# A change to a kernel

A Trainium2 kernel in Tile for eight cores. Each change is traced through the code before it is run; then its result is given, and at the end why.

## The inputs

From the reference program:

~~~python
D_MODEL = 1024
BATCH = 1
SEQ = 2048
DEPTH = 1
N_MIXERS = 2
N_POOL_LAYERS = (DEPTH + N_MIXERS - 1) // N_MIXERS
N_LRU_LAYERS = DEPTH // N_MIXERS
N_META = 16
POOL_WINDOWS = (2, 4, 8, 16)
N_POOL_GROUPS = len(POOL_WINDOWS)
POOL_GROUP = D_MODEL // N_POOL_GROUPS
LRU_WIDTH = D_MODEL
LRU_HEADS = 4
LRU_HEAD_DIM = LRU_WIDTH // LRU_HEADS
LRU_C = 8.0
CONV_WIDTH = 4
CONV_LEFT = 1
N_DIRS = 2
N_EXPERTS = 16
CAPACITY_FACTOR = 2
D_EXPERT = 2048
RMS_EPS = 1e-6
kernel_name = "hybrid_pool_rglru_ec_moe_encoder"
_drawn_inputs = setup_float32
def setup_float32(seed: int = 0) -> dict:
    key = jax.random.key(0)
    ks = jax.random.split(key, 20)
    f32 = jnp.float32
    nrm = lambda k, s: jax.random.normal(k, s, f32)
    R, H, hd = LRU_WIDTH, LRU_HEADS, LRU_HEAD_DIM
    a8 = jax.random.uniform(ks[12], (N_LRU_LAYERS, N_DIRS, R), f32, 0.9, 0.999)
    s = a8 ** (1.0 / LRU_C)
    lam = jnp.log(s) - jnp.log1p(-s)
    return {
        "x": nrm(ks[0], (BATCH, SEQ, D_MODEL)),
        "meta_tokens": nrm(ks[1], (N_META, D_MODEL)),
        "norm_mix": 1.0 + 0.02 * nrm(ks[2], (DEPTH, D_MODEL)),
        "norm_ffn": 1.0 + 0.02 * nrm(ks[3], (DEPTH, D_MODEL)),
        "norm_final": 1.0 + 0.02 * nrm(ks[4], (D_MODEL,)),
        "pool_w": nrm(ks[5], (N_POOL_LAYERS, N_POOL_GROUPS, POOL_GROUP, POOL_GROUP)) * POOL_GROUP ** -0.5,
        "pool_scale": 1.0 + 0.02 * nrm(ks[6], (N_POOL_LAYERS, D_MODEL)),
        "lru_w_in": nrm(ks[7], (N_LRU_LAYERS, D_MODEL, 2 * R)) * D_MODEL ** -0.5,
        "lru_conv_w": nrm(ks[8], (N_LRU_LAYERS, CONV_WIDTH, R)) * CONV_WIDTH ** -0.5,
        "lru_conv_b": 0.01 * nrm(ks[9], (N_LRU_LAYERS, R)),
        "lru_w_gates": nrm(ks[10], (N_LRU_LAYERS, N_DIRS, 2, H, hd, hd)) * hd ** -0.5,
        "lru_b_gates": 0.01 * nrm(ks[11], (N_LRU_LAYERS, N_DIRS, 2, H, hd)),
        "lru_lambda": lam,
        "lru_w_out": nrm(ks[13], (N_LRU_LAYERS, R, D_MODEL)) * R ** -0.5,
        "router_w": nrm(ks[14], (DEPTH, D_MODEL, N_EXPERTS)) * D_MODEL ** -0.5,
        "moe_w_gate": nrm(ks[15], (DEPTH, N_EXPERTS, D_MODEL, D_EXPERT)) * D_MODEL ** -0.5,
        "moe_w_up": nrm(ks[16], (DEPTH, N_EXPERTS, D_MODEL, D_EXPERT)) * D_MODEL ** -0.5,
        "moe_w_down": nrm(ks[17], (DEPTH, N_EXPERTS, D_EXPERT, D_MODEL)) * D_EXPERT ** -0.5,
    }
def setup_float32(seed=0):
    import zlib
    import numpy as np
    out = dict(_drawn_inputs(seed))
    spreads = {}
    factors = {'meta_tokens': 6.924,
     'norm_mix': 3.501,
     'norm_ffn': 4.969,
     'norm_final': 2.862,
     'pool_scale': 3.45}
    for name, (base, spread) in spreads.items():
        noise = np.random.default_rng([zlib.crc32(name.encode()), seed]).standard_normal(out[name].shape)
        drawn = base * np.exp(spread * noise) if base else spread * noise
        out[name] = __import__('jax').numpy.asarray(drawn.astype(out[name].dtype))
    for name, factor in factors.items():
        out[name] = (out[name] * factor).astype(out[name].dtype)
    return out
def setup_inputs():
    return {k: jnp.asarray(v).astype(jnp.bfloat16) for k, v in setup_float32(0).items()}
~~~

## The kernel

This version passes the check below.

~~~python
import numpy as np
import ml_dtypes
import concourse.bass as bass
import concourse.expressions as ex
from concourse import mybir
from concourse.replica_groups import CoreAddress, get_dma_mask_from_physical, logical_to_physical_core_id
ACT = mybir.ActivationFunctionType
ALU = mybir.AluOpType
F32, BF16, FP16, I32 = mybir.dt.float32, mybir.dt.bfloat16, mybir.dt.float16, mybir.dt.int32
AX = mybir.AxisListType
D, T, TL, CAP = 1024, 2064, 258, 258
KX = (112, 96, 96)
J0, J1 = (0, 59, 155), (120, 216, 258)
OFF = (0, 120, 277)
NB = 380
SEGS = ((0, 0, 120, True), (1, 59, 120, False), (1, 120, 216, True), (2, 155, 216, False), (2, 216, 258, True))
WINS = (2, 4, 8, 16)
GROUPS = [list(range(8))]
NPASS = 7
KEY_LO, KEY_HI = -104.0, 0.5
EPS = 1e-6
NRING, NPRE = 12, 4
CH = (256, 256, 256, 256)
def input_shard_spec():
    c = ("core_a", "core_b", "hbm")
    return {
        "moe_w_gate": (None, c, None, None),
        "moe_w_up": (None, c, None, None),
        "moe_w_down": (None, c, None, None),
    }
def _band_table():
    tab = np.zeros((8, 112, 5, NB), np.float32)
    for r in range(8):
        s = min(max(258 * r - 24, 0), 1760)
        for k in range(3):
            tout = 258 * r + np.arange(J0[k], J1[k])
            tin = np.full(112, -1000)
            tin[:96] = 16 + s + 96 * k + np.arange(96)
            if k == 0:
                tin[96:] = np.arange(16)
            eq = (tin[:, None] == tout[None]).astype(np.float32)
            cols = slice(OFF[k], OFF[k] + J1[k] - J0[k])
            tab[r, :, 4, cols] = eq
            for g, w in enumerate(WINS):
                lo = np.clip(tout - w // 2, 0, T)
                hi = np.clip(tout + w - w // 2, 0, T)
                band = (tin[:, None] >= lo) & (tin[:, None] < hi)
                tab[r, :, g, cols] = band / (hi - lo).astype(np.float32)[None] - eq
    return tab.astype(ml_dtypes.bfloat16)
C_ID, C_JM, C_J1, C_TRI, C_IOTA, C_V, C_END = 0, 128, 144, 145, 231, 317, 365
def _const_table():
    c = np.zeros((128, C_END), np.float32)
    c[:, C_ID:C_ID + 128] = np.eye(128)
    p = np.arange(128)
    c[p, C_JM + p % 16] = 1.0
    c[:, C_J1] = p % 16 + 1
    q = np.arange(86)
    c[:, C_TRI:C_TRI + 86] = (p[:, None] < q[None]).astype(np.float32) - 1.0
    c[:, C_IOTA:C_IOTA + 86] = q[None]
    t = 258 * (np.arange(24) // 3)[None] + 3 * p[:, None] + (np.arange(24) % 3)[None]
    v = np.stack([t // 16, t % 16], -1).astype(np.float32)
    c[:, C_V:C_V + 48] = v.reshape(128, 48)
    return c
def kernel(tc, ins, outs):
    nc = tc.nc
    out = outs[0]
    band_d = nc.inline_tensor(_band_table().reshape(8, 112, 5 * NB), name="bandtab")
    const_d = nc.inline_tensor(_const_table(), name="consttab")
    pid = nc.sync.partition_id()
    s0 = ex.smin(ex.smax(pid * 258 - 24, 0), 1760)
    SYNC = mybir.DependencyInfo(mybir.DependencyClass.Sync, mybir.DependencyReason.DATA)
    def after(inst, *others):
        for o in others:
            tc.add_manual_dep(inst.ins, o.ins.name, SYNC, reason="order")
    from contextlib import ExitStack
    with ExitStack() as es:
        dram = es.enter_context(tc.tile_pool(name="dram", bufs=1, space=bass.MemoryType.DRAM))
        cst = es.enter_context(tc.sbuf_pool(name="cst", bufs=1))
        wring = es.enter_context(tc.sbuf_pool(name="wring", bufs=NRING))
        sel = es.enter_context(tc.sbuf_pool(name="sel", bufs=1))
        big = es.enter_context(tc.sbuf_pool(name="big", bufs=1))
        big2 = es.enter_context(tc.sbuf_pool(name="big2", bufs=2))
        rot = es.enter_context(tc.sbuf_pool(name="rot", bufs=2))
        psm = es.enter_context(tc.psum_pool(name="psm", bufs=4))
        pst = es.enter_context(tc.psum_pool(name="pst", bufs=2))
        pss = es.enter_context(tc.psum_pool(name="pss", bufs=2))
        def mmtile(name):
            return psm.tile([128, 512], F32, name=name, tag="mm")
        def smtile(name):
            return pss.tile([128, 512], F32, name=name, tag="sm")
        def ring(name):
            return wring.tile([128, 4128], BF16, name=name, tag="w")
        r0, r1, r2, r3 = [ring(f"pre{i}") for i in range(NPRE)]
        H = r0[0:112, 0:3072].rearrange("p (k d) -> p k d", k=3)
        band = r1[0:112, 0:5 * NB].rearrange("p (g j) -> p g j", g=5)
        GS = r1[0:112, 5 * NB:9 * NB].rearrange("p (g j) -> p g j", g=4)
        h1T = r2[:, 0:2064].rearrange("p (c j) -> p c j", c=8)
        sqT = r2[:, 2064:4128].rearrange("p (c j) -> p c j", c=8)
        pT = r3[:, 0:2064].rearrange("p (c j) -> p c j", c=8)
        xT = r3[:, 2064:4128].rearrange("p (c j) -> p c j", c=8)
        onesb = cst.tile([128, 128], BF16, name="onesb")
        nc.vector.memset(onesb[:], 1.0)
        epst = cst.tile([128, 1], F32, name="epst")
        nc.vector.memset(epst[:], EPS)
        ssq = sel.tile([128, 3], F32, name="ssq")
        rstd = sel.tile([128, 3], F32, name="rstd")
        nc.vector.memset(ssq[:], 1024.0)
        nc.scalar.activation(out=rstd[:, 0:1], in_=epst[:], func=ACT.Ln)
        g24 = cst.tile([24, 128], BF16, name="g24")
        nc.scalar.dma_start(out=H[96:112, 0, :], in_=ins["meta_tokens"][:, :])
        for k in range(3):
            nc.sync.dma_start(out=H[0:96, k, :], in_=ins["x"][0][bass.ds(s0 + 96 * k, 96), :])
        ct = cst.tile([128, C_END], F32, name="ct")
        nc.scalar.dma_start(out=ct[:], in_=const_d[:, :])
        nc.sync.dma_start(out=r1[0:112, 0:5 * NB], in_=band_d[bass.ds(pid, 1), :, :].rearrange("o p f -> (o p) f"))
        for i, nm in enumerate(("norm_mix", "norm_ffn", "pool_scale")):
            nc.gpsimd.dma_start(out=g24[8 * i:8 * i + 8, :], in_=ins[nm][0].rearrange("(k p) -> k p", p=128))
        rw = cst.tile([128, 8, 16], BF16, name="rw")
        nc.gpsimd.dma_start(out=rw[:], in_=ins["router_w"][0].rearrange("(k p) e -> p k e", p=128))
        wp = cst.tile([128, 8, 256], BF16, name="wp")
        last_load = nc.sync.dma_start(out=wp[:], in_=ins["pool_w"][0].rearrange("g (c p) d -> p (g c) d", p=128))
        gfb = cst.tile([128, D], BF16, name="gfb")
        nc.sync.dma_start(out=gfb[:], in_=ins["norm_final"][:].rearrange("(o d) -> o d", o=1).broadcast_to([128, D]))
        pw = mmtile("pw")
        for _ in range(36):
            nc.tensor.matmul(pw[:, 0:128], lhsT=onesb[:], rhs=onesb[:], start=True, stop=True)
        nload = [0]
        late = []
        def load_w(e):
            wg, wu, wd = [], [], []
            def one(nm, src, shape_k, lst):
                t = ring(nm)
                tv = t[:, 0:4096].rearrange("p (k f) -> p k f", k=shape_k)
                dm = nc.sync.dma_start(out=tv, in_=src)
                nload[0] += 1
                if nload[0] > NRING - NPRE:
                    after(dm, *late)
                lst.append(tv)
            for fc in range(4):
                for nm, lst in (("moe_w_gate", wg), ("moe_w_up", wu)):
                    one(f"{nm}{e}{fc}", ins[nm][0, e].rearrange("(k p) f -> p k f", p=128)[:, :, fc * 512:(fc + 1) * 512], 8, lst)
                    yield
            for fc in range(4):
                one(f"wd{e}{fc}", ins["moe_w_down"][0, e].rearrange("(k p) d -> p k d", p=128)[:, fc * 4:(fc + 1) * 4, :], 4, wd)
                yield
            W.append((wg, wu, wd))
        W = []
        lw0 = load_w(0)
        for _ in range(NRING - NPRE):
            next(lw0)
        junk, junk2 = r0[:, 3072:4096], r2[:, 0:1024]
        nc.scalar.activation(out=junk[0:112, :], in_=H[0:112, 0, :], func=ACT.Square, accum_out=ssq[0:112, 0:1])
        nc.vector.scalar_tensor_tensor(out=junk2[0:96, :], in0=H[0:96, 1, :], scalar=1.0, in1=H[0:96, 1, :], op0=ALU.mult, op1=ALU.mult, accum_out=ssq[0:96, 1:2])
        nc.scalar.activation(out=junk[0:96, 0:640], in_=H[0:96, 2, 0:640], func=ACT.Square, accum_out=ssq[0:96, 2:3])
        ssx = sel.tile([128, 1], F32, name="ssx")
        nc.vector.scalar_tensor_tensor(out=junk2[0:96, 0:384], in0=H[0:96, 2, 640:1024], scalar=1.0, in1=H[0:96, 2, 640:1024], op0=ALU.mult, op1=ALU.mult, accum_out=ssx[0:96, :])
        nc.vector.tensor_tensor(out=ssq[0:96, 2:3], in0=ssq[0:96, 2:3], in1=ssx[0:96, :], op=ALU.add)
        nc.scalar.activation(out=rstd[:], in_=ssq[:], func=ACT.Ln, scale=1.0 / D, bias=epst[:])
        nc.scalar.activation(out=rstd[:], in_=rstd[:], func=ACT.Exp, scale=-0.5)
        for k in range(3):
            cs = slice(OFF[k], OFF[k] + J1[k] - J0[k])
            nc.vector.tensor_scalar(out=GS[0:KX[k], :, cs], in0=band[0:KX[k], 0:4, cs], scalar1=rstd[0:KX[k], k:k + 1], scalar2=None, op0=ALU.mult)
        identb = cst.tile([128, 128], BF16, name="identb")
        nc.vector.tensor_copy(out=identb[:], in_=ct[:, C_ID:C_ID + 128])
        identf = ct[:, C_ID:C_ID + 128]
        gT = pst.tile([128, 24], BF16, name="gT", tag="tr")
        nc.tensor.transpose(gT[:], g24[:], identb[0:24, 0:24])
        gcol = cst.tile([128, 24], F32, name="gcol")
        nc.vector.tensor_copy(out=gcol[:], in_=gT[:])
        rwg = cst.tile([128, 8, 17], BF16, name="rwg")
        nc.gpsimd.memset(rwg[:], 0.0)
        nc.gpsimd.tensor_tensor(out=rwg[:, :, 0:16], in0=rw[:], in1=gcol[:, 8:16].unsqueeze(2).broadcast_to([128, 8, 16]), op=ALU.mult)
        sq17 = cst.tile([128, 17], BF16, name="sq17")
        nc.gpsimd.memset(sq17[:], 0.0)
        nc.gpsimd.memset(sq17[:, 16:17], 1.0)
        jmh = cst.tile([128, 16], FP16, name="jmh")
        nc.gpsimd.tensor_copy(out=jmh[:], in_=ct[:, C_JM:C_JM + 16])
        onesh = cst.tile([128, 128], FP16, name="onesh")
        nc.gpsimd.memset(onesh[:], 1.0)
        triM = cst.tile([128, 86], BF16, name="triM")
        nc.gpsimd.tensor_copy(out=triM[:], in_=ct[:, C_TRI:C_TRI + 86])
        iotaX = cst.tile([86, 86, 24], BF16, name="iotaX")
        nc.gpsimd.tensor_copy(out=iotaX[:], in_=ct[0:86, C_IOTA:C_IOTA + 86].unsqueeze(2).broadcast_to([86, 86, 24]))
        zrow = cst.tile([128, 688], BF16, name="zrow")
        nc.gpsimd.memset(zrow[:], 0.0)
        def banded(ps, dt, rhs):
            for k, a, b, st in SEGS:
                o = OFF[k] - J0[k]
                nc.tensor.matmul(ps[:, a:b], lhsT=H[0:KX[k], k, dt * 128:(dt + 1) * 128], rhs=rhs[0:KX[k], o + a:o + b], start=st, stop=True, skip_group_check=True)
        for c in range(8):
            ps = mmtile("psx")
            banded(ps, c, band[:, 4, :])
            if c % 2:
                nc.scalar.copy(out=xT[:, c, :], in_=ps[:, 0:TL])
            else:
                nc.vector.tensor_copy(out=xT[:, c, :], in_=ps[:, 0:TL])
        for c in range(8):
            ps = mmtile("psp")
            banded(ps, c, GS[:, c // 2, :])
            if c % 2:
                nc.scalar.activation(out=pT[:, c, :], in_=ps[:, 0:TL], func=ACT.Copy, scale=gcol[:, c:c + 1])
            else:
                nc.vector.tensor_scalar(out=pT[:, c, :], in0=ps[:, 0:TL], scalar1=gcol[:, c:c + 1], scalar2=None, op0=ALU.mult)
        plT = smtile("plT")
        for dt in range(8):
            ps = mmtile("psh")
            g = dt // 2
            for c in range(2):
                nc.tensor.matmul(ps[:, 0:TL], lhsT=wp[:, g * 2 + c, (dt % 2) * 128:(dt % 2 + 1) * 128], rhs=pT[:, g * 2 + c, :], start=(c == 0), stop=(c == 1))
            nc.vector.scalar_tensor_tensor(out=h1T[:, dt, :], in0=ps[:, 0:TL], scalar=gcol[:, 16 + dt:17 + dt], in1=xT[:, dt, :], op0=ALU.mult, op1=ALU.add)
            nc.scalar.activation(out=sqT[:, dt, :], in_=h1T[:, dt, :], func=ACT.Square)
            nc.tensor.matmul(plT[0:17, 0:TL], lhsT=rwg[:, dt, :], rhs=h1T[:, dt, :], start=(dt == 0), stop=False)
            nc.tensor.matmul(plT[0:17, 0:TL], lhsT=sq17[:], rhs=sqT[:, dt, :], start=False, stop=(dt == 7))
        lgT = sel.tile([17, TL], F32, name="lgT")
        nc.vector.tensor_copy(out=lgT[:], in_=plT[0:17, 0:TL])
        plq = smtile("plq")
        for a in range(3):
            nc.tensor.transpose(plq[0:86, a * 17:(a + 1) * 17], lgT[:].rearrange("e (t a) -> e a t", a=3)[:, a, :], identf[0:17, 0:17])
        lg = plq[0:86, 0:51].rearrange("p (a e) -> p a e", e=17)
        rs2 = sel.tile([86, 3], F32, name="rs2")
        nc.scalar.activation(out=rs2[:], in_=lg[:, :, 16], func=ACT.Ln, scale=1.0 / D, bias=epst[0:86, :])
        nc.scalar.activation(out=rs2[:], in_=rs2[:], func=ACT.Exp, scale=-0.5)
        mx = sel.tile([86, 3], F32, name="mx")
        nc.vector.reduce_max(mx[:], lg[:, :, 0:16], axis=AX.X)
        z = sel.tile([86, 3, 16], F32, name="z")
        nc.vector.tensor_tensor(out=z[:], in0=lg[:, :, 0:16], in1=mx[:].unsqueeze(2).broadcast_to([86, 3, 16]), op=ALU.subtract)
        nc.vector.tensor_tensor(out=z[:], in0=z[:], in1=rs2[:].unsqueeze(2).broadcast_to([86, 3, 16]), op=ALU.mult)
        ez = sel.tile([86, 3, 16], F32, name="ez")
        nc.scalar.activation(out=ez[:], in_=z[:], func=ACT.Exp)
        se = sel.tile([86, 3], F32, name="se")
        nc.vector.reduce_sum(se[:], ez[:], axis=AX.X)
        nc.scalar.activation(out=se[:], in_=se[:], func=ACT.Ln)
        allk = []
        for i in range(2):
            krep = sel.tile([86, 3, 8, 16], F32, name=f"krep{i}")
            nc.vector.tensor_tensor(out=krep[:], in0=z[:].rearrange("p a (s e) -> p a s e", e=2)[:, :, :, i].unsqueeze(3).broadcast_to([86, 3, 8, 16]),
                                    in1=se[:].unsqueeze(2).unsqueeze(3).broadcast_to([86, 3, 8, 16]), op=ALU.subtract)
            pr = smtile("pr")
            for a in range(3):
                nc.tensor.transpose(pr[:, a * 86:(a + 1) * 86], krep[:, a].rearrange("p s j -> p (s j)"), identf[0:86, 0:86])
            krs = sel.tile([128, TL], F32, name=f"krs{i}")
            krs_i = nc.vector.tensor_scalar(out=krs[:], in0=pr[:, 0:TL], scalar1=KEY_LO, scalar2=None, op0=ALU.max)
            ak = sel.tile([128, TL], F32, name=f"allk{i}")
            with tc.collective(replica_groups=GROUPS, shared_outs=[ak[:]], sems=1) as cc:
                (rcv,) = cc.sems
                inc = cc.remote_dma_broadcast_einops(ak[:], krs[:], remote_sem=rcv, rearrange="R (S j) f -> S (R j) f", sizes={"j": 16})
                cc.wait_inc(rcv, inc, acquire=[ak[:]])
            allk.append(ak)
        hb = big.tile([86, 3, D], BF16, name="hb")
        u2 = big.tile([86, 3, D], BF16, name="u2", tag="u2")
        h1T3 = h1T.rearrange("p k (t a) -> p k a t", a=3)
        for a in range(3):
            pt = pst.tile([86, D], BF16, name="pth", tag="tr")
            for dt in range(8):
                nc.tensor.transpose(pt[:, dt * 128:(dt + 1) * 128], h1T3[:, dt, a, :], identb[:])
            nc.scalar.activation(out=u2[:, a, :], in_=pt[:], func=ACT.Copy, scale=rs2[:, a:a + 1])
            nc.scalar.copy(out=hb[:, a, :], in_=pt[:])
        ag = dram.tile([T, D], BF16, name="ag")
        with tc.collective(replica_groups=GROUPS, shared_outs=[ag[:]], sems=1) as cc:
            (rcv,) = cc.sems
            inc = cc.remote_dma_broadcast_einops(ag[:].rearrange("(q a) d -> q (a d)", a=3), u2[:].rearrange("p a d -> p (a d)"), remote_sem=rcv, repeat="R p f -> S (R p) f")
            cc.wait_inc(rcv, inc, acquire=[ag[:]])
        def topk(i, behind=()):
            ak = allk[i]
            step = (KEY_HI - KEY_LO) / 17
            lo = sel.tile([128, 1], F32, name=f"lo{i}_0")
            nc.vector.memset(lo[:], KEY_LO)
            thr = sel.tile([128, 1], F32, name=f"thr{i}_0")
            after(nc.vector.tensor_scalar(out=thr[:], in0=ct[:, C_J1:C_J1 + 1], scalar1=step, scalar2=KEY_LO, op0=ALU.mult, op1=ALU.add), *behind)
            idx = None
            for ps_i in range(NPASS):
                cnt = rot.tile([128, 1], F32, name="cnt")
                jk = rot.tile([128, TL], BF16, name="jk")
                nc.vector.tensor_scalar(out=jk[:], in0=ak[:], scalar1=thr[:], scalar2=None, op0=ALU.is_ge, op1=ALU.add, accum_out=cnt[:])
                r16 = rot.tile([128, 16], FP16, name="r16")
                nc.vector.tensor_scalar(out=r16[:], in0=jmh[:], scalar1=cnt[:], scalar2=None, op0=ALU.mult)
                pc = smtile("pc")
                nc.tensor.matmul(pc[:, 0:16], lhsT=onesh[:], rhs=r16[:], start=True, stop=True)
                nstep = step / 17
                if ps_i > 0:
                    lo2 = sel.tile([128, 1], F32, name=f"lo{i}_{ps_i}")
                    nc.vector.tensor_scalar(out=lo2[:], in0=idx[:], scalar1=step * 17, scalar2=lo[:], op0=ALU.mult, op1=ALU.add)
                    lo = lo2
                base = rot.tile([128, 1], F32, name="base")
                if ps_i < NPASS - 1:
                    nc.vector.tensor_scalar(out=base[:], in0=ct[:, C_J1:C_J1 + 1], scalar1=nstep, scalar2=lo[:], op0=ALU.mult, op1=ALU.add)
                else:
                    nc.vector.tensor_scalar(out=base[:], in0=lo[:], scalar1=step, scalar2=None, op0=ALU.add)
                idx = rot.tile([128, 1], F32, name="idx")
                j16 = rot.tile([128, 16], F32, name="j16")
                nc.vector.tensor_scalar(out=j16[:], in0=pc[:, 0:16], scalar1=CAP - 0.5, scalar2=None, op0=ALU.is_ge, op1=ALU.add, accum_out=idx[:])
                if ps_i < NPASS - 1:
                    thr = rot.tile([128, 1], F32, name="thr")
                    nc.vector.tensor_scalar(out=thr[:], in0=idx[:], scalar1=step, scalar2=base[:], op0=ALU.mult, op1=ALU.add)
                    step = nstep
            hi = sel.tile([128, 1], F32, name=f"hi{i}")
            nc.vector.tensor_scalar(out=hi[:], in0=idx[:], scalar1=step, scalar2=base[:], op0=ALU.mult, op1=ALU.add)
            lo2 = sel.tile([128, 1], F32, name=f"lo{i}_f")
            nc.vector.tensor_scalar(out=lo2[:], in0=idx[:], scalar1=step, scalar2=lo[:], op0=ALU.mult, op1=ALU.add)
            lo = lo2
            pk = smtile("pk")
            for a in range(3):
                nc.tensor.transpose(pk[0:86, a * 128:(a + 1) * 128], ak[:, a * 86:(a + 1) * 86], identf)
            kt = sel.tile([86, 8, 3], F32, name=f"kt{i}")
            after(nc.vector.tensor_copy(out=kt[:].rearrange("p r a -> p a r"), in_=pk[0:86, 0:384].rearrange("p (a r j) -> p a r j", a=3, j=16)[:, :, :, 0]), *behind)
            gt = sel.tile([86, 24], F32, name=f"gt{i}")
            nc.scalar.activation(out=gt[:], in_=kt[:].rearrange("p r a -> p (r a)"), func=ACT.Exp)
            val = sel.tile([86, 24, 4], BF16, name=f"val{i}")
            nc.gpsimd.tensor_copy(out=val[:, :, 0:2], in_=ct[0:86, C_V:C_V + 48].rearrange("p (c v) -> p c v", v=2))
            nc.gpsimd.tensor_copy(out=val[:, :, 2], in_=gt[:])
            nc.gpsimd.tensor_tensor(out=val[:, :, 3], in0=gt[:], in1=val[:, :, 2], op=ALU.subtract)
            mk = sel.tile([86, 16, 3], F32, name=f"mk{i}")
            nc.vector.tensor_scalar(out=mk[:, 0:8, :], in0=kt[:], scalar1=hi[0:86, :], scalar2=None, op0=ALU.is_ge)
            nc.vector.scalar_tensor_tensor(out=mk[:, 8:16, :], in0=kt[:], scalar=lo[0:86, :], in1=mk[:, 0:8, :], op0=ALU.is_ge, op1=ALU.subtract)
            rs = sel.tile([86, 16], F32, name=f"rs{i}")
            nc.vector.reduce_sum(rs[:], mk[:], axis=AX.X)
            rsb = sel.tile([86, 2, 16], BF16, name=f"rsb{i}")
            nc.vector.tensor_copy(out=rsb[:, 1, :], in_=rs[:])
            nc.vector.tensor_tensor_scan(rsb[:, 0, :], onesb[0:86, 0:16], rs[:], 0.0, ALU.mult, ALU.add)
            pp = smtile("pp")
            nc.tensor.matmul(pp[0:86, 0:16], lhsT=triM[0:86, :], rhs=rsb[:, 1, :], start=True, stop=False)
            nc.tensor.matmul(pp[0:86, 0:16], lhsT=onesb[0:86, 0:86], rhs=rsb[:, 0, :], start=False, stop=True)
            lp = sel.tile([86, 16, 3], F32, name=f"lp{i}")
            nc.gpsimd.memset(lp[:], 1.0)
            nc.vector.tensor_scalar(out=lp[:, :, 1], in0=mk[:, :, 0], scalar1=1.0, scalar2=None, op0=ALU.add)
            nc.vector.scalar_tensor_tensor(out=lp[:, :, 2], in0=mk[:, :, 0], scalar=1.0, in1=mk[:, :, 1], op0=ALU.add, op1=ALU.add)
            nc.vector.tensor_tensor(out=lp[:], in0=lp[:], in1=pp[0:86, 0:16].unsqueeze(2).broadcast_to([86, 16, 3]), op=ALU.add)
            nc.vector.tensor_tensor(out=lp[:], in0=lp[:], in1=mk[:], op=ALU.mult)
            pos = sel.tile([86, 24], F32, name=f"pos{i}")
            nc.vector.scalar_tensor_tensor(out=pos[:], in0=lp[:, 0:8, :].rearrange("p r a -> p (r a)"), scalar=-1.0, in1=lp[:, 8:16, :].rearrange("p r a -> p (r a)"), op0=ALU.add, op1=ALU.add)
            qoh = sel.tile([86, 3, 24], BF16, name=f"qoh{i}")
            nc.vector.tensor_scalar(out=qoh[:, 1, :], in0=pos[:], scalar1=85.5, scalar2=None, op0=ALU.is_ge)
            nc.vector.tensor_scalar(out=qoh[:, 2, :], in0=pos[:], scalar1=171.5, scalar2=None, op0=ALU.is_ge)
            nc.vector.scalar_tensor_tensor(out=pos[:], in0=qoh[:, 1, :], scalar=-86.0, in1=pos[:], op0=ALU.mult, op1=ALU.add)
            m24 = sel.tile([86, 24], BF16, name=f"m24{i}")
            nc.vector.scalar_tensor_tensor(out=m24[:], in0=qoh[:, 2, :], scalar=-86.0, in1=pos[:], op0=ALU.mult, op1=ALU.add)
            nc.gpsimd.tensor_scalar(out=qoh[:, 0, :], in0=qoh[:, 1, :], scalar1=-1.0, scalar2=1.0, op0=ALU.mult, op1=ALU.add)
            nc.gpsimd.tensor_tensor(out=qoh[:, 1, :], in0=qoh[:, 1, :], in1=qoh[:, 2, :], op=ALU.subtract)
            R = sel.tile([86, 24, 3, 4], BF16, name=f"R{i}")
            for q in range(3):
                nc.gpsimd.tensor_tensor(out=R[:, :, q, :], in0=val[:], in1=qoh[:, q, :].unsqueeze(2).broadcast_to([86, 24, 4]), op=ALU.mult)
            M1 = sel.tile([86, 86, 24], BF16, name="M1")
            nc.vector.tensor_tensor(out=M1[:], in0=iotaX[:], in1=m24[:].unsqueeze(1).broadcast_to([86, 86, 24]), op=ALU.is_equal)
            px = smtile("px")
            for c in range(24):
                nc.tensor.matmul(px[0:86, 0:12], lhsT=M1[:, :, c], rhs=R[:, c].rearrange("p q v -> p (q v)"), start=(c == 0), stop=(c == 23))
            xv = sel.tile([86, 3, 4], F32, name=f"xv{i}")
            nc.vector.tensor_copy(out=xv[:].rearrange("p q v -> p (q v)"), in_=px[0:86, 0:12])
            tki = sel.tile([86, 3], I32, name=f"tki{i}")
            tki_i = nc.vector.scalar_tensor_tensor(out=tki[:], in0=xv[:, :, 0], scalar=16.0, in1=xv[:, :, 1], op0=ALU.mult, op1=ALU.add)
            gate = sel.tile([86, 3], F32, name=f"gate{i}")
            nc.vector.tensor_tensor(out=gate[:], in0=xv[:, :, 2], in1=xv[:, :, 3], op=ALU.add)
            xg = [big.tile([86, D], BF16, name=f"xg{q}") for q in range(3)]
            gi = []
            for q in range(3):
                gi.append(nc.gpsimd.indirect_dma_start(out=xg[q][:], out_offset=None, in_=ag[:], in_offset=bass.IndirectOffsetOnAxis(ap=tki[:, q:q + 1].bitcast(mybir.dt.uint32), axis=0)))
            return xg, tki, gate, tki_i, gi
        def transposed(xg, behind=()):
            xsT = rot.tile([128, 8, TL], BF16, name="xsT")
            for dt in range(8):
                pt = pst.tile([128, TL], BF16, name="pt", tag="tr")
                for q in range(3):
                    tr = nc.tensor.transpose(pt[:, q * 86:(q + 1) * 86], xg[q][:, dt * 128:(dt + 1) * 128], identb[0:86, 0:86])
                    after(tr, *behind)
                if dt % 2:
                    nc.scalar.activation(out=xsT[:, dt, :], in_=pt[:], func=ACT.Copy, scale=gcol[:, 8 + dt:9 + dt])
                else:
                    nc.vector.tensor_scalar(out=xsT[:, dt, :], in0=pt[:], scalar1=gcol[:, 8 + dt:9 + dt], scalar2=None, op0=ALU.mult)
            return xsT
        dense = [dram.tile([T, w], BF16, name=f"dense{c}") for c, w in enumerate(CH)]
        zeroed = []
        def zero_dense(behind):
            for c, w in enumerate(CH):
                flat = dense[c][:].rearrange("t d -> (t d)")
                n = T * w // 128
                src = zrow[:, 0:n // 6].unsqueeze(1).broadcast_to([128, 6, n // 6])
                zi = nc.sync.dma_start(out=flat.rearrange("(p s f) -> p s f", p=128, s=6), in_=src)
                after(zi, *behind)
                zeroed.append(zi)
        acc = big.tile([86, 3, D], F32, name="acc")
        fsc = sel.tile([86, len(CH), 3], F32, name="fsc")
        scattered = {}
        def expert(i, xsT, tki, gate):
            wg, wu, wd = W[i]
            hid = big.tile([128, 16, TL], BF16, name="hid")
            for f in range(16):
                fc, fo = f // 4, (f % 4) * 128
                pg, pu = mmtile("pg"), mmtile("pu")
                for k in range(8):
                    nc.tensor.matmul(pg[:, 0:TL], lhsT=wg[fc][:, k, fo:fo + 128], rhs=xsT[:, k, :], start=(k == 0), stop=(k == 7))
                for k in range(8):
                    nc.tensor.matmul(pu[:, 0:TL], lhsT=wu[fc][:, k, fo:fo + 128], rhs=xsT[:, k, :], start=(k == 0), stop=(k == 7))
                sg = rot.tile([128, TL], F32, name="sg")
                nc.scalar.activation(out=sg[:], in_=pg[:, 0:TL], func=ACT.Silu)
                yield nc.vector.tensor_tensor(out=hid[:, f, :], in0=pu[:, 0:TL], in1=sg[:], op=ALU.mult)
            d0 = 0
            for c, w in enumerate(CH):
                ys = rot.tile([86, 3, w], BF16, name="ys")
                for dl in range(w // 128):
                    dt = d0 // 128 + dl
                    py = mmtile("py")
                    for f in range(16):
                        nc.tensor.matmul(py[:, 0:TL], lhsT=wd[f // 4][:, f % 4, dt * 128:(dt + 1) * 128], rhs=hid[:, f, :], start=(f == 0), stop=(f == 15))
                    ysT = rot.tile([128, TL], BF16, name="ysT")
                    nc.scalar.copy(out=ysT[:], in_=py[:, 0:TL])
                    pt = pst.tile([128, 3, 128], BF16, name="ptb", tag="tr")
                    for q in range(3):
                        nc.tensor.transpose(pt[0:86, q, :], ysT[:, q * 86:(q + 1) * 86], identb[:])
                    nc.vector.tensor_tensor(out=ys[:, :, dl * 128:(dl + 1) * 128], in0=pt[0:86], in1=gate[:].unsqueeze(2).broadcast_to([86, 3, 128]), op=ALU.mult)
                dn = dense[c]
                mine = []
                for q in range(3):
                    kw = {"compute_op": ALU.add} if i == 1 else {}
                    sc = nc.gpsimd.indirect_dma_start(out=dn[:], out_offset=bass.IndirectOffsetOnAxis(ap=tki[:, q:q + 1].bitcast(mybir.dt.uint32), axis=0), in_=ys[:, q, :], in_offset=None, **kw)
                    for m in mine:
                        tc.declare_no_dep(sc.ins, m.ins, reason="slots are distinct rows")
                    after(sc, *(scattered[c] if i == 1 else [zeroed[c]]))
                    mine.append(sc)
                scattered[c] = mine
                if i == 0:
                    d0 += w
                    continue
                rv = big2.tile([86, 8, 3 * w], BF16, name="rv")
                with tc.collective(replica_groups=GROUPS, shared_outs=[rv[:]], sems=1) as cc:
                    (rcv,) = cc.sems
                    inc = cc.remote_dma_broadcast_einops(rv[:], dn[:].rearrange("(q a) d -> q (a d)", a=3), remote_sem=rcv, rearrange="R (S p) f -> S p R f")
                    after(cc.last_trigger, *mine)
                    cc.wait_inc(rcv, inc, acquire=[rv[:]])
                last = c == len(CH) - 1
                if c < len(CH) - 2:
                    nc.vector.tensor_tensor(out=rv[:, 0:4, :], in0=rv[:, 0:4, :], in1=rv[:, 4:8, :], op=ALU.add)
                    nc.vector.tensor_tensor(out=rv[:, 0:2, :], in0=rv[:, 0:2, :], in1=rv[:, 2:4, :], op=ALU.add)
                    nc.vector.tensor_tensor(out=rv[:, 0, :], in0=rv[:, 0, :], in1=rv[:, 1, :], op=ALU.add)
                    nc.vector.tensor_tensor(out=acc[:, :, d0:d0 + w], in0=hb[:, :, d0:d0 + w], in1=rv[:, 0, :].rearrange("p (a d) -> p a d", a=3), op=ALU.add)
                else:
                    for h0 in range(0, w, 128):
                        pa = mmtile("pa")
                        for r in range(8):
                            nc.tensor.matmul(pa[0:86, 0:384], lhsT=identb[0:86, 0:86], rhs=rv[:, r, :].rearrange("p (a d) -> p a d", a=3)[:, :, h0:h0 + 128], start=(r == 0), stop=(r == 7))
                        nc.vector.tensor_tensor(out=acc[:, :, d0 + h0:d0 + h0 + 128], in0=hb[:, :, d0 + h0:d0 + h0 + 128], in1=pa[0:86, 0:384].rearrange("p (a d) -> p a d", a=3), op=ALU.add)
                jf = rot.tile([86, 256], BF16, name="jf")
                for a in range(3):
                    nc.scalar.activation(out=jf[:, 0:w], in_=acc[:, a, d0:d0 + w], func=ACT.Square, accum_out=fsc[:, c, a:a + 1])
                eng = nc.vector if last else nc.gpsimd
                eng.tensor_tensor(out=acc[:, :, d0:d0 + w], in0=acc[:, :, d0:d0 + w], in1=gfb[0:86, d0:d0 + w].unsqueeze(1).broadcast_to([86, 3, w]), op=ALU.mult)
                d0 += w
        xg0, tki0, gate0, tki_i0, gi0 = topk(0)
        late += gi0
        zero_dense(gi0)
        for _ in lw0:
            pass
        ex0 = expert(0, transposed(xg0), tki0, gate0)
        marks = [next(ex0)]
        xg1, tki1, gate1, _, gi1 = topk(1, behind=(tki_i0,))
        for _ in load_w(1):
            pass
        marks += list(ex0)
        for _ in expert(1, transposed(xg1, behind=(marks[13],)), tki1, gate1):
            pass
        fin = big.tile([86, 3, D], BF16, name="fin", tag="u2")
        fs = sel.tile([86, 3], F32, name="fs")
        nc.vector.reduce_sum(fs[:], fsc[:].rearrange("p c a -> p a c"), axis=AX.X)
        nc.scalar.activation(out=fs[:], in_=fs[:], func=ACT.Ln, scale=1.0 / D, bias=epst[0:86, :])
        nc.scalar.activation(out=fs[:], in_=fs[:], func=ACT.Exp, scale=-0.5)
        pieces = [(0, 0), (1, 0), (0, 1), (1, 1), (2, 0), (2, 1)]
        for a, h in pieces:
            cs = slice(h * 512, (h + 1) * 512)
            if a == 1:
                nc.scalar.activation(out=fin[:, a, cs], in_=acc[:, a, cs], func=ACT.Copy, scale=fs[:, a:a + 1])
            else:
                nc.vector.tensor_scalar(out=fin[:, a, cs], in0=acc[:, a, cs], scalar1=fs[:, a:a + 1], scalar2=None, op0=ALU.mult)
        fa = [ring(f"fa{n}")[0:86, 0:4096].rearrange("p (r d) -> p r d", r=8) for n in range(6)]
        with tc.collective(replica_groups=GROUPS, shared_outs=fa, sems=6) as cc:
            for arm in tc.SwitchCoreId([mybir.EngineType.Pool], n=128):
                rank = arm.logical % 8
                root = logical_to_physical_core_id(arm.logical - rank, arm.node_id_4)
                pa = CoreAddress.from_physical(root)
                mask = get_dma_mask_from_physical(arm.pa.phys, root)
                for n, (a, h) in enumerate(pieces):
                    cc.remote_dma(fa[n][:, rank, :], fin[:, a, h * 512:(h + 1) * 512], remote_sem=cc.sems[n], pid=pa.pnc, routing_id=pa.rid, dma_engine_mask=mask)
                if rank == 0:
                    total = 0
                    for r in range(8):
                        peer = logical_to_physical_core_id(arm.logical + r, arm.node_id_4)
                        total += bin(get_dma_mask_from_physical(peer, root)).count("1")
                    for n in range(6):
                        cc.wait_inc(cc.sems[n], total, acquire=[fa[n]])
        with tc.If(pid == 0):
            for n, (a, h) in enumerate(pieces):
                cs = slice(h * 512, (h + 1) * 512)
                p0 = 6 if a == 0 else 5
                t0 = 3 * p0 + a - 16
                nc.sync.dma_start(out=out[0][258 - 16:2048, cs].rearrange("(r p a) d -> p r a d", r=7, a=3)[:, :, a, :], in_=fa[n][:, 1:8, :])
                nc.sync.dma_start(out=out[0][bass.DynSlice(t0, 86 - p0, 3), cs], in_=fa[n][p0:86, 0, :])
~~~

## The check

Each version is built for the chip and then run in the instruction-level simulator with its race detector on. The run must end, and the outputs must be finite and agree with the reference within bounds. A version can fail by a data race, a semaphore race, a deadlock, NaN or inf, wrong values, a read of memory that it has not written, or a refusal by the build. The simulator fills memory that was never written with NaN and refuses most reads of bytes that still belong to an earlier tile. Tile gives a tile its slot at its first write; tiles of one tag take their slots in the order in which the code first writes them, while other ready work may be reordered; a deadlock over slots is found when the kernel is built.

## Change 1, to the kernel above

~~~diff
--- before.py
+++ after.py
@@ -20,7 +20,7 @@
 KEY_LO, KEY_HI = -104.0, 0.5
 EPS = 1e-6
 NRING, NPRE = 12, 4
-CH = (256, 256, 256, 256)
+CH = (256, 256, 256, 128, 128)
 def input_shard_spec():
     c = ("core_a", "core_b", "hbm")
     return {
@@ -105,7 +105,7 @@
         ssq = sel.tile([128, 3], F32, name="ssq")
         rstd = sel.tile([128, 3], F32, name="rstd")
         nc.vector.memset(ssq[:], 1024.0)
-        nc.scalar.activation(out=rstd[:, 0:1], in_=epst[:], func=ACT.Ln)
+        nc.scalar.preload_act_table_set("natural_log_exp_and_others")
         g24 = cst.tile([24, 128], BF16, name="g24")
         nc.scalar.dma_start(out=H[96:112, 0, :], in_=ins["meta_tokens"][:, :])
         for k in range(3):
@@ -125,7 +125,7 @@
         for _ in range(36):
             nc.tensor.matmul(pw[:, 0:128], lhsT=onesb[:], rhs=onesb[:], start=True, stop=True)
         nload = [0]
-        late = []
+        late, held = [], []
         def load_w(e):
             wg, wu, wd = [], [], []
             def one(nm, src, shape_k, lst):
@@ -135,6 +135,8 @@
                 nload[0] += 1
                 if nload[0] > NRING - NPRE:
                     after(dm, *late)
+                elif nload[0] > 6:
+                    held.append(dm)
                 lst.append(tv)
             for fc in range(4):
                 for nm, lst in (("moe_w_gate", wg), ("moe_w_up", wu)):
@@ -179,8 +181,8 @@
         nc.gpsimd.memset(onesh[:], 1.0)
         triM = cst.tile([128, 86], BF16, name="triM")
         nc.gpsimd.tensor_copy(out=triM[:], in_=ct[:, C_TRI:C_TRI + 86])
-        iotaX = cst.tile([86, 86, 24], BF16, name="iotaX")
-        nc.gpsimd.tensor_copy(out=iotaX[:], in_=ct[0:86, C_IOTA:C_IOTA + 86].unsqueeze(2).broadcast_to([86, 86, 24]))
+        iotaX = cst.tile([86, 86, 2], BF16, name="iotaX")
+        nc.gpsimd.tensor_copy(out=iotaX[:], in_=ct[0:86, C_IOTA:C_IOTA + 86].unsqueeze(2).broadcast_to([86, 86, 2]))
         zrow = cst.tile([128, 688], BF16, name="zrow")
         nc.gpsimd.memset(zrow[:], 0.0)
         def banded(ps, dt, rhs):
@@ -202,15 +204,21 @@
             else:
                 nc.vector.tensor_scalar(out=pT[:, c, :], in0=ps[:, 0:TL], scalar1=gcol[:, c:c + 1], scalar2=None, op0=ALU.mult)
         plT = smtile("plT")
-        for dt in range(8):
-            ps = mmtile("psh")
-            g = dt // 2
-            for c in range(2):
-                nc.tensor.matmul(ps[:, 0:TL], lhsT=wp[:, g * 2 + c, (dt % 2) * 128:(dt % 2 + 1) * 128], rhs=pT[:, g * 2 + c, :], start=(c == 0), stop=(c == 1))
-            nc.vector.scalar_tensor_tensor(out=h1T[:, dt, :], in0=ps[:, 0:TL], scalar=gcol[:, 16 + dt:17 + dt], in1=xT[:, dt, :], op0=ALU.mult, op1=ALU.add)
-            nc.scalar.activation(out=sqT[:, dt, :], in_=h1T[:, dt, :], func=ACT.Square)
+        def logit_part(dt):
             nc.tensor.matmul(plT[0:17, 0:TL], lhsT=rwg[:, dt, :], rhs=h1T[:, dt, :], start=(dt == 0), stop=False)
             nc.tensor.matmul(plT[0:17, 0:TL], lhsT=sq17[:], rhs=sqT[:, dt, :], start=False, stop=(dt == 7))
+        with tc.manual_schedule(engines={mybir.EngineType.PE}):
+            for dt in range(8):
+                ps = mmtile("psh")
+                g = dt // 2
+                for c in range(2):
+                    nc.tensor.matmul(ps[:, 0:TL], lhsT=wp[:, g * 2 + c, (dt % 2) * 128:(dt % 2 + 1) * 128], rhs=pT[:, g * 2 + c, :], start=(c == 0), stop=(c == 1))
+                nc.vector.scalar_tensor_tensor(out=h1T[:, dt, :], in0=ps[:, 0:TL], scalar=gcol[:, 16 + dt:17 + dt], in1=xT[:, dt, :], op0=ALU.mult, op1=ALU.add)
+                nc.scalar.activation(out=sqT[:, dt, :], in_=h1T[:, dt, :], func=ACT.Square)
+                if dt >= 3:
+                    logit_part(dt - 3)
+            for dt in range(5, 8):
+                logit_part(dt)
         lgT = sel.tile([17, TL], F32, name="lgT")
         nc.vector.tensor_copy(out=lgT[:], in_=plT[0:17, 0:TL])
         plq = smtile("plq")
@@ -229,7 +237,7 @@
         nc.scalar.activation(out=ez[:], in_=z[:], func=ACT.Exp)
         se = sel.tile([86, 3], F32, name="se")
         nc.vector.reduce_sum(se[:], ez[:], axis=AX.X)
-        nc.scalar.activation(out=se[:], in_=se[:], func=ACT.Ln)
+        lse_i = nc.scalar.activation(out=se[:], in_=se[:], func=ACT.Ln)
         allk = []
         for i in range(2):
             krep = sel.tile([86, 3, 8, 16], F32, name=f"krep{i}")
@@ -253,13 +261,29 @@
             pt = pst.tile([86, D], BF16, name="pth", tag="tr")
             for dt in range(8):
                 nc.tensor.transpose(pt[:, dt * 128:(dt + 1) * 128], h1T3[:, dt, a, :], identb[:])
-            nc.scalar.activation(out=u2[:, a, :], in_=pt[:], func=ACT.Copy, scale=rs2[:, a:a + 1])
+            after(nc.scalar.activation(out=u2[:, a, :], in_=pt[:], func=ACT.Copy, scale=rs2[:, a:a + 1]), lse_i)
             nc.scalar.copy(out=hb[:, a, :], in_=pt[:])
         ag = dram.tile([T, D], BF16, name="ag")
         with tc.collective(replica_groups=GROUPS, shared_outs=[ag[:]], sems=1) as cc:
             (rcv,) = cc.sems
             inc = cc.remote_dma_broadcast_einops(ag[:].rearrange("(q a) d -> q (a d)", a=3), u2[:].rearrange("p a d -> p (a d)"), remote_sem=rcv, repeat="R p f -> S (R p) f")
+            for dm in held:
+                after(dm, cc.last_trigger)
             cc.wait_inc(rcv, inc, acquire=[ag[:]])
+        def prep(i):
+            ak = allk[i]
+            pk = smtile("pk")
+            for a in range(3):
+                nc.tensor.transpose(pk[0:86, a * 128:(a + 1) * 128], ak[:, a * 86:(a + 1) * 86], identf)
+            kt = sel.tile([86, 8, 3], F32, name=f"kt{i}")
+            nc.vector.tensor_copy(out=kt[:].rearrange("p r a -> p a r"), in_=pk[0:86, 0:384].rearrange("p (a r j) -> p a r j", a=3, j=16)[:, :, :, 0])
+            gt = sel.tile([86, 24], F32, name=f"gt{i}")
+            nc.scalar.activation(out=gt[:], in_=kt[:].rearrange("p r a -> p (r a)"), func=ACT.Exp)
+            val = sel.tile([86, 24, 4], BF16, name=f"val{i}")
+            nc.gpsimd.tensor_copy(out=val[:, :, 0:2], in_=ct[0:86, C_V:C_V + 48].rearrange("p (c v) -> p c v", v=2))
+            nc.gpsimd.tensor_copy(out=val[:, :, 2], in_=gt[:])
+            nc.gpsimd.tensor_tensor(out=val[:, :, 3], in0=gt[:], in1=val[:, :, 2], op=ALU.subtract)
+            return kt, val
         def topk(i, behind=()):
             ak = allk[i]
             step = (KEY_HI - KEY_LO) / 17
@@ -298,17 +322,7 @@
             lo2 = sel.tile([128, 1], F32, name=f"lo{i}_f")
             nc.vector.tensor_scalar(out=lo2[:], in0=idx[:], scalar1=step, scalar2=lo[:], op0=ALU.mult, op1=ALU.add)
             lo = lo2
-            pk = smtile("pk")
-            for a in range(3):
-                nc.tensor.transpose(pk[0:86, a * 128:(a + 1) * 128], ak[:, a * 86:(a + 1) * 86], identf)
-            kt = sel.tile([86, 8, 3], F32, name=f"kt{i}")
-            after(nc.vector.tensor_copy(out=kt[:].rearrange("p r a -> p a r"), in_=pk[0:86, 0:384].rearrange("p (a r j) -> p a r j", a=3, j=16)[:, :, :, 0]), *behind)
-            gt = sel.tile([86, 24], F32, name=f"gt{i}")
-            nc.scalar.activation(out=gt[:], in_=kt[:].rearrange("p r a -> p (r a)"), func=ACT.Exp)
-            val = sel.tile([86, 24, 4], BF16, name=f"val{i}")
-            nc.gpsimd.tensor_copy(out=val[:, :, 0:2], in_=ct[0:86, C_V:C_V + 48].rearrange("p (c v) -> p c v", v=2))
-            nc.gpsimd.tensor_copy(out=val[:, :, 2], in_=gt[:])
-            nc.gpsimd.tensor_tensor(out=val[:, :, 3], in0=gt[:], in1=val[:, :, 2], op=ALU.subtract)
+            kt, val = prepped[i]
             mk = sel.tile([86, 16, 3], F32, name=f"mk{i}")
             nc.vector.tensor_scalar(out=mk[:, 0:8, :], in0=kt[:], scalar1=hi[0:86, :], scalar2=None, op0=ALU.is_ge)
             nc.vector.scalar_tensor_tensor(out=mk[:, 8:16, :], in0=kt[:], scalar=lo[0:86, :], in1=mk[:, 0:8, :], op0=ALU.is_ge, op1=ALU.subtract)
@@ -339,11 +353,13 @@
             R = sel.tile([86, 24, 3, 4], BF16, name=f"R{i}")
             for q in range(3):
                 nc.gpsimd.tensor_tensor(out=R[:, :, q, :], in0=val[:], in1=qoh[:, q, :].unsqueeze(2).broadcast_to([86, 24, 4]), op=ALU.mult)
-            M1 = sel.tile([86, 86, 24], BF16, name="M1")
-            nc.vector.tensor_tensor(out=M1[:], in0=iotaX[:], in1=m24[:].unsqueeze(1).broadcast_to([86, 86, 24]), op=ALU.is_equal)
+            M1 = sel.tile([86, 12, 86, 2], BF16, name="M1")
             px = smtile("px")
-            for c in range(24):
-                nc.tensor.matmul(px[0:86, 0:12], lhsT=M1[:, :, c], rhs=R[:, c].rearrange("p q v -> p (q v)"), start=(c == 0), stop=(c == 23))
+            for hh in range(2):
+                cs = slice(6 * hh, 6 * hh + 6)
+                nc.vector.tensor_tensor(out=M1[:, cs], in0=iotaX[:].unsqueeze(1).broadcast_to([86, 6, 86, 2]), in1=m24[:].rearrange("p (c j) -> p c j", j=2)[:, cs, :].unsqueeze(2).broadcast_to([86, 6, 86, 2]), op=ALU.is_equal)
+                for c in range(12 * hh, 12 * hh + 12):
+                    nc.tensor.matmul(px[0:86, 0:12], lhsT=M1[:, c // 2, :, c % 2], rhs=R[:, c].rearrange("p q v -> p (q v)"), start=(c == 0), stop=(c == 23))
             xv = sel.tile([86, 3, 4], F32, name=f"xv{i}")
             nc.vector.tensor_copy(out=xv[:].rearrange("p q v -> p (q v)"), in_=px[0:86, 0:12])
             tki = sel.tile([86, 3], I32, name=f"tki{i}")
@@ -427,23 +443,28 @@
                     after(cc.last_trigger, *mine)
                     cc.wait_inc(rcv, inc, acquire=[rv[:]])
                 last = c == len(CH) - 1
-                if c < len(CH) - 2:
-                    nc.vector.tensor_tensor(out=rv[:, 0:4, :], in0=rv[:, 0:4, :], in1=rv[:, 4:8, :], op=ALU.add)
-                    nc.vector.tensor_tensor(out=rv[:, 0:2, :], in0=rv[:, 0:2, :], in1=rv[:, 2:4, :], op=ALU.add)
-                    nc.vector.tensor_tensor(out=rv[:, 0, :], in0=rv[:, 0, :], in1=rv[:, 1, :], op=ALU.add)
-                    nc.vector.tensor_tensor(out=acc[:, :, d0:d0 + w], in0=hb[:, :, d0:d0 + w], in1=rv[:, 0, :].rearrange("p (a d) -> p a d", a=3), op=ALU.add)
-                else:
-                    for h0 in range(0, w, 128):
-                        pa = mmtile("pa")
-                        for r in range(8):
-                            nc.tensor.matmul(pa[0:86, 0:384], lhsT=identb[0:86, 0:86], rhs=rv[:, r, :].rearrange("p (a d) -> p a d", a=3)[:, :, h0:h0 + 128], start=(r == 0), stop=(r == 7))
-                        nc.vector.tensor_tensor(out=acc[:, :, d0 + h0:d0 + h0 + 128], in0=hb[:, :, d0 + h0:d0 + h0 + 128], in1=pa[0:86, 0:384].rearrange("p (a d) -> p a d", a=3), op=ALU.add)
+                rv4 = rv[:].rearrange("p r (a d) -> p r a d", a=3)
+                if last:
+                    wm = mmtile("wm")
+                    for _ in range(24):
+                        nc.tensor.matmul(wm[:], lhsT=onesb[:], rhs=gfb[:, 0:512], start=True, stop=True)
+                    pa = mmtile("pa")
+                    for r in range(8):
+                        nc.tensor.matmul(pa[0:86, 0:192], lhsT=identb[0:86, 0:86], rhs=rv4[:, r, :, 0:64], start=(r == 0), stop=(r == 7))
+                lo_d = 64 if last else 0
+                ds = slice(lo_d, w)
+                for n in (4, 2, 1):
+                    nc.vector.tensor_tensor(out=rv4[:, 0:n, :, ds], in0=rv4[:, 0:n, :, ds], in1=rv4[:, n:2 * n, :, ds], op=ALU.add)
+                nc.vector.tensor_tensor(out=acc[:, :, d0 + lo_d:d0 + w], in0=hb[:, :, d0 + lo_d:d0 + w], in1=rv4[:, 0, :, ds], op=ALU.add)
+                if last:
+                    nc.vector.tensor_tensor(out=acc[:, :, d0:d0 + 64], in0=hb[:, :, d0:d0 + 64], in1=pa[0:86, 0:192].rearrange("p (a d) -> p a d", a=3), op=ALU.add)
                 jf = rot.tile([86, 256], BF16, name="jf")
                 for a in range(3):
                     nc.scalar.activation(out=jf[:, 0:w], in_=acc[:, a, d0:d0 + w], func=ACT.Square, accum_out=fsc[:, c, a:a + 1])
                 eng = nc.vector if last else nc.gpsimd
                 eng.tensor_tensor(out=acc[:, :, d0:d0 + w], in0=acc[:, :, d0:d0 + w], in1=gfb[0:86, d0:d0 + w].unsqueeze(1).broadcast_to([86, 3, w]), op=ALU.mult)
                 d0 += w
+        prepped = [prep(0), prep(1)]
         xg0, tki0, gate0, tki_i0, gi0 = topk(0)
         late += gi0
         zero_dense(gi0)
@@ -451,12 +472,13 @@
             pass
         ex0 = expert(0, transposed(xg0), tki0, gate0)
         marks = [next(ex0)]
-        xg1, tki1, gate1, _, gi1 = topk(1, behind=(tki_i0,))
+        xg1, tki1, gate1, _, gi1 = topk(1, behind=(marks[0],))
         for _ in load_w(1):
             pass
         marks += list(ex0)
         for _ in expert(1, transposed(xg1, behind=(marks[13],)), tki1, gate1):
             pass
+        nc.scalar.preload_act_table_set("natural_log_exp_and_others")
         fin = big.tile([86, 3, D], BF16, name="fin", tag="u2")
         fs = sel.tile([86, 3], F32, name="fs")
         nc.vector.reduce_sum(fs[:], fsc[:].rearrange("p c a -> p a c"), axis=AX.X)
~~~

### Trace

1. Hunks, in order.
 - `CH` becomes five chunks: `dense`, `zeroed`, `scattered`, `fsc`, `ys` and `rv` follow it.
 - The first `Ln` on `rstd[:, 0:1]` becomes `preload_act_table_set`.
 - `held` collects some weight loads (tag `w`).
 - `iotaX` shrinks to [86, 86, 2].
 - The `psh` loop delays the logit matmuls by three and runs under `manual_schedule` on PE (tags `mm`, `sm`).
 - `lse_i` orders the `u2` copies.
 - Held loads wait for the `ag` trigger.
 - `prep` takes `pk`, `kt`, `gt`, `val` out of `topk`.
 - `M1` becomes [86, 12, 86, 2], built in halves.
 - Chunk reduction is rewritten; `wm` and a smaller `pa` appear in the last chunk.
 - `behind` becomes `marks[0]`; a second table preload comes before `fin`.

2. `CH` sums to 256·3 + 128·2 = 1024. In `zero_dense` with w = 128, n = 2064·128/128 = 2064 and n//6 = 344, so 6·344 = 2064 covers a partition exactly, inside `zrow`'s 688. `zeroed` gets five entries, so `zeroed[4]` exists. In `expert`, d0 runs 0, 256, 512, 768, 896; for w = 128 `range(w // 128)` has one trip with dt = 6, then dt = 7. `wd[...][:, f % 4, 896:1024]` is in range. Every column of `acc` is written, and `fsc[:, c, a]` is filled for c = 0..4 before the `reduce_sum`.

3. Does `rv` still match the remote write? For w = 128, `dn` seen as `(q a) d -> q (a d)` is [688, 384]; split as R (S p) f with p = 86 it lands in [86, 8, 384]. Tag `rv` has two slots of the largest size, 8·768·2 = 12288 bytes, as before. Chunk 2 reuses chunk 0's slot, whose last local readers are the vector adds; chunk 4 reuses chunk 2's. How peers learn that a slot is free sits in `tc.collective`, whose lines are not printed; the same handover is needed at chunks 2, 3 and 4, and all go through `shared_outs`.

4. What did the removed `Ln` supply? It wrote `rstd[:, 0:1]`, but `nc.scalar.activation(out=rstd[:], in_=ssq[:], func=ACT.Ln, ...)` writes all of `rstd` before `GS` reads it, and `ssq` is memset first. The replacement names a set that the Trainium skill lists as holding both exp and ln. A preload that is moved costs time only, provided that loads are still placed before activations that need another set; the skill says that a compiler pass does this. The builder call's body is not printed.

5. Held loads: with NRING − NPRE = 8, `nload` 7 and 8 go into `held` (gate and up of fc = 3). Each then gets `after(dm, cc.last_trigger)`, a dependency on an instruction coded later. Is there a cycle? The trigger needs `u2`, which needs `h1T`, `rs2` and `lse_i`; these come from r0..r3, `wp`, `rwg` and constants, not from the weight loads. Tag `w` has 12 slots: four pre tiles plus eight loads, so 7 and 8 wait for no release. Load 9 is first written after them, and it already waits for `late` = `gi0`, which reads `ag`, so it lies behind the same trigger.

6. Can the SP queue block itself? SP carries the x loads, band, `wp` and `gfb`, coded earlier and ready earlier; a held load is ready only once the trigger is scheduled, and the scheduler works on a whole traced graph at context exit. The trigger needs no SP transfer coded after the held loads. Whether the builder accepts an edge from a later instruction is not shown by any line; the edge adds no cycle.

7. The `psh` loop: PE issues psh0, psh1, psh2, psh3, logit 0, psh4, logit 1, ... psh7, logit 4, then logits 5, 6, 7. Does psh4 wait for something PE does later? Tag `mm` has four slots, so psh4 needs psh0 free, and its only reader is the Vector `scalar_tensor_tensor` for dt = 0. Logit 0 needs `sqT[:, 0]` from ScalarE. By data and by tag `mm`, neither waits on later PE work.

8. Accumulation in `plT`: order is dt 0..7, `start` only on the first matmul, `stop` on the second at dt = 7. The interleaved psh groups sit in other banks, since two live tiles never share one; a `first_mm` clears its own 2 KiB bank only, as the Trainium skill's page on PSUM says. The `has_written` bits of `plT` therefore survive.

9. `after(u2 copy, lse_i)`: `lse_i` depends on `se`, `ez`, `z`, `mx`, `plq`, none of which read `pth`. The two `tr` slots turn over after the copies. That edge only delays.

10. `prep`: `prepped` is assigned before `topk(0)` runs, and `kt`, `val` are unpacked from it before `mk` and `R` read them; `gt` is used only inside `prep`. Tag `sm` order becomes pr0, pr1, pk0, pk1, pc... with two slots. pc0 must follow pk1's first write, which waits for `allk[1]`. Does that collective wait on `topk(0)`? Its inputs `krs1`, `pr` and `krep1` precede it, so the delay ends. pk0 is freed by the `kt0` copy. The f-string names keep `kt0` and `kt1` in separate slots.

11. `M1`: `m24` viewed as (c j), j = 2, gives column c at [c//2, c%2], and the lhsT `M1[:, c // 2, :, c % 2]` picks the same column. For hh = 0, cs = 0:6 and c = 0..11, so c//2 is 0..5; for hh = 1, c = 12..23, so 6..11. Every read byte is written first. `iotaX[p, q, j]` = q, so the equality is unchanged. Operands have three free dims with zero steps, as `krep`'s do; lhsT has element step 2, a plain free step. `px` starts at c = 0 and stops at 23 in one bank. Size per partition is 4128 bytes again, while `iotaX` falls from 4128 to 344, so space shrinks.

12. Reduction, n = 4, 2, 1: ranks 0..3 += 4..7, 0..1 += 2..3, 0 += 1. Output and in0 are identical views; in1 is disjoint. For chunks 0..3 `ds` is the whole width. In the last chunk Vector handles 64:128 and PE sums 0:64 over r = 0..7 into `pa[0:86, 0:192]`. Does PE read columns that the adds overwrite? The adds touch only `ds` = 64:128, while the matmul reads 0:64. Both halves of `acc` are written before the Squares. Bf16 tree rounding now covers more columns, with the same kind of error as the earlier chunks; it is small beside the bounds that two such chunks already met.

13. `wm`: bf16 `onesb` and loaded `gfb[:, 0:512]`, 512 fp32 outputs, one bank, never read. It occupies one of four `mm` slots between py and pa, and is released after its own matmuls, so pa can proceed.

14. `behind=(marks[0],)`: `marks[0]` is the f = 0 `hid` product, depending on `xsT`, load 1 and 2 and topk(0). Does anything there need topk(1)? `xg` for topk(1) waits on `transposed(xg0)`, coded earlier. `M1` has one slot, freed by topk(0)'s px matmuls. No cycle. `prep(1)` no longer waits on `behind`, and needs only `allk[1]`.

15. Weighing: shapes, banks, slots and orders close. The riskiest new access is the pair of held loads waiting on a later-coded trigger; it closes on the trigger's inputs, which end at `u2` and never at the weights. What remains are the unprinted builder calls `manual_schedule` and `preload_act_table_set`. The forecast is a pass.

Verdict before the run: it passes the check (chance of passing: 85 in 100).

### Result

The version deadlocked.

~~~text
concourse.bass_interp.DeadlockException: Deadlock detected!
Tile psx_268 (needed by I-269, InstMatmult from kernel.py::191) is waiting for a slot of tag 'mm' of pool 'psm' (bufs=4); all of that tag's slots are held by psx_240, psx_247, psx_254, psx_261.
If the tiles on a line above must be live at the same time, raise bufs= for their tag or give some of them another tag.
Core 0, ins I-204, InstDMACopy from kernel.py::134 deadlocked waiting for instruction I-496, InstRemoteDMABroadcastHostgenTriggerAnt from kernel.py::269 to complete in instruction I-204
Core 0, ins I-206, InstDMACopy from kernel.py::134 deadlocked waiting for instruction I-496, InstRemoteDMABroadcastHostgenTriggerAnt from kernel.py::269 to complete in instruction I-206
Core 0, ins I-206, InstDMACopy from kernel.py::134 deadlocked waiting for instruction I-204, InstDMACopy from kernel.py::134 to start in instruction I-206
Core 0, ins I-208, InstTensorScalarPtr from kernel.py::155 deadlocked waiting for instruction I-206, InstDMACopy from kernel.py::134 to start in instruction I-208
Core 0, ins I-211, InstTensorScalarPtr from kernel.py::158 deadlocked waiting for instruction I-208, InstTensorScalarPtr from kernel.py::155 to complete in instruction I-211
Core 0, ins I-211, InstTensorScalarPtr from kernel.py::158 deadlocked waiting for instruction I-206, InstDMACopy from kernel.py::134 to start in instruction I-211
Core 0, ins I-212, InstTensorTensor from kernel.py::159 deadlocked waiting for instruction I-211, InstTensorScalarPtr from kernel.py::158 to complete in instruction I-212
Core 0, ins I-213, InstActivation from kernel.py::160 deadlocked waiting for instruction I-208, InstTensorScalarPtr from kernel.py::155 to complete in instruction I-213
Core 0, ins I-213, InstActivation from kernel.py::160 deadlocked waiting for instruction I-212, InstTensorTensor from kernel.py::159 to complete in instruction I-213
Core 0, ins I-214, InstActivation from concourse/k
~~~

## Trying a fix

I-204 and I-206 (line 134) are loads 7 and 8, put in `held`; they wait for the `ag` trigger I-496. I-208 (line 155) is the `scalar_tensor_tensor` into `junk2`, the first write of `r2`. Tag `w` keeps first writes in code order, so it waits for I-206 to start. Yet I-496 needs `u2`, hence `h1T` in `r2`: a cycle. `r3` stands behind `r2`, so likely the `xT` copies stall and four psx tiles keep the `mm` slots that psx_268 needs. The message is cut after I-214. `after(dm, cc.last_trigger)` set it off; step 5 checked releases only. A repair must put the first writes of `r2` and `r3` before the held loads. Coding loads 7 and 8 after the `xT` loop does so, keeps the holding, and adds no write.

~~~diff
--- before.py
+++ after.py
@@ -149,5 +149,5 @@
         W = []
         lw0 = load_w(0)
-        for _ in range(NRING - NPRE):
+        for _ in range(NRING - NPRE - 2):
             next(lw0)
         junk, junk2 = r0[:, 3072:4096], r2[:, 0:1024]
@@ -204,4 +204,6 @@
             else:
                 nc.vector.tensor_scalar(out=pT[:, c, :], in0=ps[:, 0:TL], scalar1=gcol[:, c:c + 1], scalar2=None, op0=ALU.mult)
+        for _ in range(2):
+            next(lw0)
         plT = smtile("plT")
         def logit_part(dt):
~~~

First writes of tag `w` become r0, r1, loads 1 to 6, r2, r3, loads 7 and 8: still 12 tiles in 12 slots. Only load 9 follows the held pair, and it already waits for `gi0`, behind the same trigger. The counter still reads 7 and 8 when `held` is filled, before the `ag` block. The remaining risk is a second fault behind the deadlock, in the delayed logits, `prep`, or the five-chunk reduction; their orders close on the trace, so a pass is likelier. Chance of passing: 84 in 100.

The patched version passed the check.

The run confirms that coding loads 7 and 8 after the `xT` loop ends the deadlock; no chip ran the patched version. It cures the fault and keeps the hold. No hunk was tested alone. "Step 5 checked releases only": it also traced inputs. "A repair must" is too strict: a separate tag for `r2` and `r3` would also break that wait, if its slots fit in SBUF; that was not run. "Only load 9 follows the held pair": every later load and `fa` tile does.

## Why change 1 failed

The rule that decides is given with the check: tiles of one tag are first written in the order in which the code writes them, so a tile can wait for another that it shares no data with. Before the change the eight loads had the same place ahead of `r2` and `r3`, but no added dependency held them, so their turn passed without waiting for the `ag` trigger.

On a chip. The build stops while the instructions are being ordered, so no program exists and nothing reaches a chip.

The trace in hindsight. Step 5 went wrong, and step 6 rests on it. Step 5 counted "four pre tiles plus eight loads, so 7 and 8 wait for no release". The count of 12 is right, but it shows only that slots suffice. Listing the four pre tiles ahead of the loads matches the order of the `ring(f"pre{i}")` calls, and the tile() call gives no slot.

Step 5 did name `r0` to `r3` among the trigger's sources, but followed data alone and concluded "not from the weight loads". Listing first writes would have shown otherwise: H meta for `r0`, `band` for `r1`, eight loads, then `junk2` in `r2` and `xT` in `r3`. Step 6's "adds no cycle" is false, and so are step 15's claims that the orders close and that the pair of held loads closes. Step 7's slot check is true, but it covers tag `mm` and not tag `w`.

To carry over. When the first write of a tile is made to wait for a later-coded instruction, list its tag's tiles by first write, not by tile() call, and check that no tile of the tag first written after it feeds, directly or through others, the instruction waited for.
